# A change to a kernel

A Trainium2 kernel in raw Bass. Each change is traced through the code before it is run; then its result is given, and at the end why.

## The inputs

From the reference program:

~~~python
D_MODEL = 1024
BATCH = 1
SEQ = 1024
DEPTH = 2
DEC_BATCH = 8
DEC_SEQ = 8
PAST_LEN = 1024
PAGE_SIZE = 128
RWKV_HEADS = 12
RWKV_HS = 64
W_RWKV = RWKV_HEADS * RWKV_HS
LORA_W = 64
LORA_A = 64
LORA_V = 32
LNX_EPS = 64e-5
SHIFT_FIRST = 3 * W_RWKV + LORA_W + LORA_A
SHIFT_REST = SHIFT_FIRST + LORA_V
DIFF_HEADS = 6
DIFF_HD = 64
W_DIFF = DIFF_HEADS * 2 * DIFF_HD
MEM_TOKENS = 256
MEM_HEADS = 4
MEM_HD = 64
W_MEM = MEM_HEADS * MEM_HD
MIX = W_RWKV + W_MEM
ROPE_THETA = 10000.0
Q_BLOCK = 128
NORM_EPS = 1e-6
NEG_INF = -1e30
kernel_name = "yoco_rwkv7_diffattn_mem_decoder_step"
~~~

The reference program's inputs, by name, type and shape:

~~~text
x_prompt: float32 [1, 1024, 1024]
x_sample: float32 [8, 8, 1024]
mem_prompt: float32 [1, 256, 1024]
state_wkv: float32 [1, 8, 12, 64, 64]
state_shift: float32 [1, 8, 1024]
cache_k: float32 [80, 128, 6, 2, 64]
cache_v: float32 [80, 128, 6, 128]
cache_mem_k: float32 [2, 8, 256, 4, 64]
cache_mem_v: float32 [2, 8, 256, 4, 64]
page_table: int32 [8, 8]
norm_g: float32 [2, 1024]
a_w_in_first: float32 [1024, 3712]
a_mu_first: float32 [2432]
a_w_in_rest: float32 [0, 1024, 3744]
a_mu_rest: float32 [0, 2464]
a_w0: float32 [1, 768]
a_w_up: float32 [1, 64, 768]
a_a0: float32 [1, 768]
a_a_up: float32 [1, 64, 768]
a_v0: float32 [0, 768]
a_v_up: float32 [0, 32, 768]
a_k_k: float32 [1, 768]
a_k_a: float32 [1, 768]
a_r_k: float32 [1, 768]
a_lnx_g: float32 [1, 768]
a_lnx_b: float32 [1, 768]
kv_norm_g: float32 [1024]
kv_w: float32 [1024, 1536]
kv_k_g: float32 [64]
b_w_in: float32 [1, 1024, 2048]
b_q_g: float32 [1, 64]
b_lam: float32 [1, 4, 64]
b_subln_g: float32 [1, 128]
mem_norm_g: float32 [2, 1024]
mem_w_kv: float32 [2, 1024, 512]
mem_k_g: float32 [2, 64]
mem_q_g: float32 [2, 64]
w_out: float32 [2, 1024, 1024]
~~~

## The kernel

This version passes the check below. Parts that the changes do not touch are left out, as marked.

~~~python
import math
from contextlib import ExitStack
import numpy as np
import concourse.bass as bass
from concourse import mybir
F32 = mybir.dt.float32
I32 = mybir.dt.int32
ALU = mybir.AluOpType
ACT = mybir.ActivationFunctionType
X = mybir.AxisListType.X
P = 128
D = 1024
KC = D // P
SEQ = 1024
NT = SEQ // P
B = 8
TS = 8
NS = B * TS
TT = SEQ + NS
TX = TT + B
NTILE = NT + 1
# ... lines 22 to 25 left out
DH = 6
PAGES = 8
MEMT = 256
# ... lines 29 to 35 left out
def rows_of(n):
    return P if n < NT else NS
def make_constants():
    t = np.arange(P)
    parts, at = {}, 0
# ... lines 41 to 46 left out
        parts[name] = (at, a.shape[1])
# ... lines 48 to 52 left out
    early = at
# ... lines 54 to 77 left out
    half = 32
# ... lines 79 to 86 left out
    cuts = [0, early, late, at]
# ... lines 88 to 102 left out
for _name, _w in (("lnx_g", 768), ("lnx_b", 768), ("k_g", 64), ("q_g", 64), ("subln", 128), ("lam", 256),
# ... lines 104 to 108 left out
class Chain:
    def __init__(self, eng, sem):
        self.eng, self.sem, self.n = eng, sem, 0
    def __call__(self, ins):
        self.n += 1
        ins.then_inc(self.sem, 1)
# ... lines 115 to 121 stand in the diff
    def __enter__(self):
        self.ctx = ExitStack()
        self.signals = []
        return self
    def __exit__(self, *a):
        self.ctx.__exit__(*a)
        if a[0] is None:
            self.nc.clear_and_free_semaphores(self.signals)
            self.nc.all_engine_barrier()
    def sb(self, name, shape, dt=F32):
        return self.ctx.enter_context(self.nc.sbuf_tensor(f"{self.name}_{name}", shape, dt))
    def sem(self, name):
        if "stored" in name:
            return STORE_SIGNALS[f"{self.name}_{name}"]
        self.signals.append(self.nc.alloc_semaphore(f"{self.name}_{name}"))
        return self.signals[-1]
    def sems(self, names):
        return [self.sem(x) for x in names.split()]
    def block(self):
        return self.ctx.enter_context(self.nc.Block())
def bcast(ap, shape):
    return ap.broadcast_to(shape)
def load_tensors(nc, name, pairs, fills=()):
    with Stage(nc, name) as st:
        loaded, filled = st.sems("loaded filled")
        block = st.block()
        @block.sync
        def _(sp):
            for dst, src in pairs:
                sp.dma_start(dst, src).then_inc(loaded, 16)
            sp.wait_ge(loaded, 16 * len(pairs))
        if fills:
            @block.vector
            def _(dve):
                for dst, value in fills:
                    nc.vector.memset(dst, value).then_inc(filled, 1)
# ... lines 158 to 169 left out
def project(pe, wide, base, w, xT, width=TX, k_outer=False):
# ... lines 171 to 175 left out
def front(nc, i, mem, base, vecs, eps, masks, rows, x_sb, xT, wide, bank, omu, lora, up, rw_w, mkT, mv, spare, spare2, out_k, out_v, shifts):
    FIRST = 5
    GROUPED = [range(0, FIRST), range(FIRST, NTILE)]
    with Stage(nc, "front") as st:
# ... lines 180 to 197 left out
        x_loaded = [st.sem(f"x_loaded{n}") for n in range(NTILE)]
        w_loaded = [st.sem(f"w_loaded{layer}") for layer in range(2)]
# ... lines 200 to 207 left out
        block = st.block()
        last = NS + B
        ident = const_view([base], "ident")
# ... lines 211 to 302 left out
        def _(act):
# ... lines 304 to 314 left out
            def out(n):
                act.wait_ge(turned, 2 * n + 1)
                c = last if n == NT else P
                nc.scalar.copy(xT[:, 0:4, n * P:n * P + c],
                               ring(2 * n).rearrange("p (k t) -> p k t", k=4)[:, :, 0:c]).then_inc(act_out, 1)
# ... lines 320 to 355 left out
            for j, (a, b) in enumerate(COLS):
                ps, mu = wide[:, LEAD + a:LEAD + b], vec(vecs, "mu", 18)
                act.wait_ge(lora_mm, j + 1)
                if j < 2:
                    ins = nc.scalar.activation(prev[:, 1 + a:1 + b], ps, ACT.Copy, scale=mu)
                else:
                    nc.scalar.activation(prev[:, 1 + a:1 + SEQ], ps[:, 0:SEQ - a], ACT.Copy, scale=mu)
                    nc.scalar.activation(prev_s[:, :, 1:TS + 1], ps[:, SEQ - a:TT - a].rearrange("p (b t) -> p b t", b=B), ACT.Copy, scale=mu)
                    ins = nc.scalar.activation(prev_s[:, :, 0], ps[:, TT - a:TX - a], ACT.Copy, scale=mu)
# ... lines 365 to 374 left out
        def _(pool):
            pool.wait_ge(mxg0_ready, 1)
            nc.gpsimd.tensor_tensor(mxT[:, :, :], mxT[:, :, :], bcast(vec(vecs, "memg1").unsqueeze(2), [P, KC, MEMT]),
                                    ALU.mult).then_inc(mxg1_ready, 1)
        @block.vector
        def _(dve):
# ... lines 381 to 385 left out
            def out(n):
                dve.wait_ge(turned, 2 * n + 2)
                c = last if n == NT else P
                nc.vector.tensor_copy(xT[:, 4:8, n * P:n * P + c],
                                      ring(2 * n + 1).rearrange("p (k t) -> p k t", k=4)[:, :, 0:c]).then_inc(dve_out, 1)
            def sums(layer):
# ... lines 392 to 436 left out
            for j, (a, b) in enumerate(COLS):
# ... lines 438 to 440 left out
                ins = nc.vector.scalar_tensor_tensor(out=lora[:, a:e], in0=ps[:, 0:e - a], scalar=omu_, in1=prev[:, a:e], op0=ALU.mult,
                                                     op1=ALU.add)
                if j == 2:
                    ins = nc.vector.scalar_tensor_tensor(out=lora[:, SEQ:TT].rearrange("p (b t) -> p b t", b=B),
# ... lines 445 to 447 left out
CH = 64
NCHUNK = TT // CH
NPC = NCHUNK - 1
# ... lines 451 to 475 left out
def rwkv_pairs(nc, w_in, state_d, new_state_p, new_state_s, const, vecs, rows, omu, xT, wide, bank, lora, up, w, mq, y_m, y_last, y_d):
    ident = const_view(const, "ident")
# ... lines 478 to 480 left out
    half = [slice(0, HS), slice(HS, P)]
    with Stage(nc, "rwkv") as st:
# ... lines 483 to 494 left out
        mm_ = st.sb("mm", [P, NCHUNK, CH])
# ... lines 496 to 514 left out
        w_loaded = [st.sem(f"w_loaded{i}") for i in range(2)]
# ... lines 516 to 527 left out
        block = st.block()
# ... lines 529 to 533 left out
        JOBS = "KRVG"
# ... lines 535 to 605 left out
        def _(pe):
            def turned(out, src, d):
# ... lines 608 to 618 left out
            def projection_part(q, x):
# ... lines 620 to 624 left out
                if kind in JOBS:
                    load = JOBS.index(kind)
# ... lines 627 to 981 left out
        def _(dve):
# ... lines 983 to 1090 left out
            for p in range(PAIRS):
# ... lines 1092 to 1128 left out
                for n in range(NPC):
# ... lines 1130 to 1147 left out
                    if n == 6:
                        dve.wait_ge(sas_mm, p + 1)
                        link(nc.vector.tensor_copy(sas_sb[:, :], bank[:, 2, HS:2 * HS]))
                        for c, t in ((0, sas_sb[:, :]), (1, v_tok[:, NPC, :])):
                            ins = nc.vector.tensor_tensor(expd[:, c, :, :], bcast(own_seq.unsqueeze(2), [P, B, HS]),
# ... lines 1153 to 1169 left out
def gates_and_queries(nc, name, w_d, chunks, xT, gain, vecs, mq_g, const, wide, mqT, gates):
    JOBS = [("q", 0), ("q", 1), ("g", 0), ("s", 0), ("s", 1), ("g", 1)]
    with Stage(nc, name) as st:
        w = st.sb("w", [P, 4, KC, P])
        sq = st.sb("sq", [P, 2, TT])
        w_loaded = [st.sem(f"w_loaded{i}") for i in range(4)]
        gained, ready, q_read, s_read, g_read, tanh_ready, sq_ready, rn_ready, done = st.sems(
            "gained ready q_read s_read g_read tanh_ready sq_ready rn_ready done")
        block = st.block()
# ... lines 1179 to 1181 left out
        def _(sp):
            for j, c in enumerate(chunks):
                sp.dma_start(w[:, j, :, :].rearrange("p k c -> p (k c)"), w_d[c]).then_inc(w_loaded[j], 16)
        @block.gpsimd
        def _(pool):
            for j in range(len(chunks)):
                pool.wait_ge(w_loaded[j], 16)
                nc.gpsimd.tensor_tensor(w[:, j], w[:, j], bcast(gain.unsqueeze(2), [P, KC, P]), ALU.mult).then_inc(gained, 1)
# ... lines 1190 to 1240 left out
class FirstSums:
    def __init__(self, nc, w_d, w, ys, y_d, y_r, h, h_load, bank):
        self.nc, self.w_d, self.w, self.ys, self.y_d, self.y_r, self.h, self.h_load, self.bank = nc, w_d, w, ys, y_d, y_r, h, h_load, bank
        self.units = [(half, n) for half in range(2) for n in range(NTILE)]
        self.parts = [(u, k) for u in range(len(self.units)) for k in range(len(ys))]
        blocks = 84
        cuts = [p * blocks // (3 * NT) for p in range(3 * NT + 1)] + [88, 93, 102, len(self.parts)]
        self.share = [range(cuts[p], cuts[p + 1]) for p in range(POINTS)]
    def begin(self, st):
        self.w_loaded = [st.sem(f"w_loaded{half}") for half in range(2)]
        self.y_loaded = [st.sem(f"y_loaded{part}") for part in range(2)]
        self.h_loaded = [st.sem(f"h_loaded{n}") for n in range(NTILE)]
        self.unit_mm, self.added = st.sems("unit_mm added")
    def loads(self, sp):
        nk = len(self.ys)
        w_src = self.w_d.rearrange("p (k c) -> p k c", k=KC)
        def rows_in(n):
            r = rows_of(n)
            src = self.h_load[1] if n == NT else self.h_load[0][n * P:(n + 1) * P, :]
# ... lines 1260 to 1274 left out
    def pe(self, pe, point):
        for x in self.share[point]:
            u, k = self.parts[x]
            half, n = self.units[u]
            r = rows_of(n)
            if k == 0:
                pe.wait_ge(self.w_loaded[half], 16)
                pe.wait_ge(self.y_loaded[n >= 4], 16)
                if u >= 2:
                    pe.wait_ge(self.added, u - 1)
            mm = pe.matmul(self.bank[0:r, 5 + 2 * (u % 2), :], self.ys[k][:, n * P:n * P + r],
                           self.w[:, k, half * 512:(half + 1) * 512], start=(k == 0), stop=(k == len(self.ys) - 1))
            if k == len(self.ys) - 1:
                mm.then_inc(self.unit_mm, 1)
    def act(self, act, point):
        pass
    def dve(self, dve, point):
        for x in self.share[point]:
            u, k = self.parts[x]
            if k < len(self.ys) - 1:
                continue
            half, n = self.units[u]
            r = rows_of(n)
            dve.wait_ge(self.unit_mm, u + 1)
            dve.wait_ge(self.h_loaded[n], 16)
            hh = self.h[0:r, n, half * 512:(half + 1) * 512]
            self.nc.vector.tensor_tensor(hh, hh, self.bank[0:r, 5 + 2 * (u % 2), :], ALU.add).then_inc(self.added, 1)
class PromptGates:
    def __init__(self, nc, w_d, chunks, w, gain, xT, gates, bank):
        self.nc, self.w_d, self.chunks, self.w, self.gain, self.xT, self.gates, self.bank = nc, w_d, chunks, w, gain, xT, gates, bank
        last = len(chunks) - 2
        self.units = [(c, j) for c in range(last) for j in range(3)] + [(c, j) for j in range(3) for c in (last, last + 1)]
        self.parts = [(u, k) for u in range(len(self.units)) for k in range(KC)]
        cuts = [p * len(self.parts) // (3 * NT) for p in range(3 * NT + 1)] + [len(self.parts)] * 4
        self.share = [range(cuts[p], cuts[p + 1]) for p in range(POINTS)]
# ... lines 1310 to 1314 left out
    def begin(self, st):
        self.w_loaded = [st.sem(f"w_loaded{n}") for n in range(2)]
        self.gained, self.unit_mm, self.tanh_ready, self.read = st.sems("gained unit_mm tanh_ready read")
# ... lines 1318 to 1331 left out
    def pe(self, pe, point):
        for x in self.share[point]:
            u, k = self.parts[x]
            c, a, b, out = self.piece(u)
            if k == 0:
                pe.wait_ge(self.gained, c + 1)
                if u >= 2:
                    pe.wait_ge(self.read, u - 1)
            mm = pe.matmul(out, self.w[:, c % 2, k, :], self.xT[:, k, a:b], start=(k == 0), stop=(k == KC - 1))
            if k == KC - 1:
                mm.then_inc(self.unit_mm, 1)
# ... lines 1343 to 1349 left out
    def dve(self, dve, point):
        for x in self.share[point]:
            u, k = self.parts[x]
            if k == KC - 1:
                c, a, b, ps = self.piece(u)
                g = self.gates[c][:, a:b]
                dve.wait_ge(self.tanh_ready, u + 1)
                self.nc.vector.scalar_tensor_tensor(out=g, in0=g, scalar=1.0, in1=ps, op0=ALU.add, op1=ALU.mult).then_inc(self.read, 1)
def memory_attention(nc, name, layer, mqT, mkT, mv, cmk, cmv, gates, const, ones, bank, between, scratch=None, ahead=()):
    ident = const_view(const, "ident")
    SC = HS ** -0.5
    with Stage(nc, name) as st:
# ... lines 1362 to 1385 left out
        block = st.block()
        @block.sync
        def _(sp):
            between.loads(sp)
            between.before_keys(sp)
            for c in range(2):
                sp.dma_start(kn[:, :, c, :], cmk[layer][:, c * P:(c + 1) * P, :].rearrange("b p d -> p b d")).then_inc(k_loaded, 16)
            between.before_values(sp)
            for c in range(2):
                sp.dma_start(vn[:, :, c, :], cmv[layer][:, c * P:(c + 1) * P, :].rearrange("b p d -> p b d")).then_inc(v_loaded, 16)
            for dst, src in ahead:
                sp.dma_start(dst, src).then_inc(ahead_loaded, 16)
            if ahead:
                sp.wait_ge(ahead_loaded, 16 * len(ahead))
        @block.gpsimd
        def _(pool):
            between.pool(pool)
        @block.tensor
        def _(pe):
# ... lines 1405 to 1425 left out
            for n in range(NT):
# ... lines 1427 to 1430 left out
                for part in range(2):
                    if 2 * n + part >= 1:
                        pe.wait_ge(pT_ready, 2 * n + part)
                    for i in range(4):
                        hh = 2 * part + i // 2
# ... lines 1436 to 1488 left out
        def _(act):
# ... lines 1490 to 1492 left out
            def exps(n):
# ... lines 1494 to 1496 left out
                for i in range(4):
                    ins = nc.scalar.activation(pr[:, n % 2, i, :], bank[:, 2 * (n % 2) + i // 2, (i % 2) * MEMT:(i % 2 + 1) * MEMT],
# ... lines 1499 to 1521 left out
        def _(dve):
# ... lines 1523 to 1561 left out
            for i in range(2):
                ins = nc.vector.tensor_scalar(dg[:, i * P:(i + 1) * P], ident[:, :], mxT[:, i:i + 1], None, ALU.mult)
# ... lines 1564 to 1581 left out
def weights_in(scratch):
    return scratch[:, :, :].rearrange("p k t -> p (k t)")[:, 0:KC * D].rearrange("p (k c) -> p k c", k=KC)
def last_sums_and_norm(nc, name, w, ys, h, xT, bank, ident, h_store):
# ... lines 1585 to 1587 left out
    with Stage(nc, name) as st:
# ... lines 1589 to 1592 left out
        cleared, unit_mm, added, rstd_ready, xn_ready, turned, act_out, dve_out, act_chain, stored = st.sems(
            "cleared unit_mm added rstd_ready xn_ready turned act_out dve_out act_chain stored")
        block = st.block()
# ... lines 1596 to 1598 left out
        def _(pool):
            for m, n in enumerate(ORDER):
                r = rows_of(n)
                pool.wait_ge(added, 2 * m + 2)
                pool.dma_start(h_store[1] if n == NT else h_store[0][n * P:(n + 1) * P, :], h[0:r, n, :]).then_inc(stored, 16)
            pool.wait_ge(stored, 16 * NTILE)
        @block.tensor
        def _(pe):
            def products(tiles):
                for n in tiles:
                    r = rows_of(n)
                    for half in range(2):
                        j = 2 * AT[n] + half
                        if j >= 4:
                            pe.wait_ge(added, j - 3)
# ... lines 1614 to 1616 left out
                        mm.then_inc(unit_mm, 1)
            def turns(tiles):
                for n in tiles:
                    m, r = AT[n], rows_of(n)
                    pe.wait_ge(xn_ready, m + 1)
                    for half in range(2):
# ... lines 1623 to 1627 left out
                        mm.then_inc(turned, 1)
# ... lines 1629 to 1634 left out
        def _(act):
            link = Chain(act, act_chain)
            def roots(tiles):
                for n in tiles:
                    m, r = AT[n], rows_of(n)
                    act.wait_ge(added, 2 * m + 2)
# ... lines 1641 to 1644 left out
            def out(tiles):
                for n in tiles:
                    m, r = AT[n], rows_of(n)
                    act.wait_ge(turned, 2 * m + 1)
                    nc.scalar.copy(xT[:, 0:4, n * P:n * P + r], ring(2 * m).rearrange("p (k t) -> p k t", k=4)[:, :, 0:r]).then_inc(act_out, 1)
# ... lines 1650 to 1656 left out
        def _(dve):
            def adds(tiles):
                for n in tiles:
                    r = rows_of(n)
                    for half in range(2):
                        j = 2 * AT[n] + half
                        dve.wait_ge(unit_mm, j + 1)
                        hh = h[0:r, n, half * 512:(half + 1) * 512]
                        nc.vector.tensor_tensor(hh, hh, bank[0:r, j % 4, :], ALU.add).then_inc(added, 1)
            def scales(g):
                dve.wait_ge(rstd_ready, g + 1)
                for n in GROUPED[g]:
                    m, r = AT[n], rows_of(n)
                    if m >= 3:
                        dve.wait_ge(turned, 2 * m - 4)
                    nc.vector.tensor_scalar(scaled[0:r, m % 3, :], h[0:r, n, :], rstd[0:r, m:m + 1], None, ALU.mult).then_inc(xn_ready, 1)
            def out(tiles):
                for n in tiles:
                    m, r = AT[n], rows_of(n)
                    dve.wait_ge(turned, 2 * m + 2)
                    nc.vector.tensor_copy(xT[:, 4:8, n * P:n * P + r],
                                          ring(2 * m + 1).rearrange("p (k t) -> p k t", k=4)[:, :, 0:r]).then_inc(dve_out, 1)
            nc.vector.memset(ss[:, :], 1.0).then_inc(cleared, 1)
            adds(GROUPED[0])
            for g in range(1, len(GROUPED)):
                adds(GROUPED[g])
                scales(g - 1)
# ... lines 1684 to 1731 stand in the diff
        w = st.sb("w", [P, 2, KC, W])
        raw = st.sb("raw", [P, NTILE, W])
        rot = st.sb("rot", [P, NTILE, W])
        sq = st.sb("sq", [P, 2, W])
        ss = st.sb("ss", [P, NTILE * 6])
        w_loaded = [st.sem(f"w_loaded{i}") for i in range(2)]
        (gained, mm_done, raw_ready, sq_ready, ss_ready, rs_ready, rot_ready, turned, turned_out, v_ready, k_stored,
         v_stored, zeroed, dve_chain, act_chain) = st.sems(
            "gained mm_done raw_ready sq_ready ss_ready rs_ready rot_ready turned turned_out v_ready k_stored "
            "v_stored zeroed dve_chain act_chain")
        block = st.block()
# ... lines 1743 to 1745 left out
        def _(sp):
            for i, (kind, half) in enumerate(GRP):
                src = q_w[half] if kind == "q" else kv_w[half + 2 * (kind == "v")]
                if i >= 2:
                    sp.wait_ge(mm_done, NTILE * (i - 1))
                sp.dma_start(w[:, i % 2, :, :].rearrange("p k c -> p (k c)"), src).then_inc(w_loaded[i % 2], 16)
        @block.gpsimd
        def _(pool):
            def gained_weights(i):
                kind = GRP[i][0]
                g = vec(vecs, "bg" if kind == "q" else "kvg")
                pool.wait_ge(w_loaded[i % 2], 16 * (i // 2 + 1))
# ... lines 1758 to 1760 left out
            for i, (kind, half) in enumerate(GRP):
                if i + 1 < len(GRP):
                    gained_weights(i + 1)
                for n in range(NTILE):
                    r = rows_of(n)
                    if kind == "v":
                        dst = v_out[1] if n == NT else v_out[0][n * P:(n + 1) * P, :]
                        pool.wait_ge(v_ready, NTILE * nv + n + 1)
                        pool.dma_start(dst[:, half * W:(half + 1) * W], V[0:r, n, half * W:(half + 1) * W]).then_inc(v_stored, 16)
                    elif kind == "k":
                        dst = k_out[1] if n == NT else k_out[0][n * P:(n + 1) * P, :]
                        if n == 0:
                            pool.wait_ge(rot_ready, nk + 1)
                        pool.dma_start(dst[:, half * W:(half + 1) * W], rot[0:r, n, :]).then_inc(k_stored, 16)
# ... lines 1775 to 1779 left out
        def _(pe):
            nn = 0
            def turn(g):
                pe.wait_ge(rot_ready, g + 1)
                for n in range(NTILE):
# ... lines 1785 to 1790 left out
                    mm.then_inc(turned, 1)
            for i in range(len(GRP)):
                pe.wait_ge(gained, i + 1)
                for n in range(NTILE):
# ... lines 1795 to 1801 left out
                    mm.then_inc(mm_done, 1)
# ... lines 1803 to 1807 left out
        def _(act):
            link = Chain(act, act_chain)
            nn = nv = 0
            def turn_out(g):
                dst, half = ((KT, 0), (KT, 1), (QT, 0), (QT, 1))[g]
# ... lines 1813 to 1882 left out
        block = st.block()
        lv = row(rows2, "lam").rearrange("p (a b d) -> p a b d", a=2, b=2)
        @block.vector
        def _(dve):
            link = Chain(dve, chain)
            link(nc.vector.tensor_tensor(prod[:, :, :], lv[:, :, 0, :], lv[:, :, 1, :], ALU.mult))
            nc.vector.tensor_reduce(two[:, :], prod[:, :, :], X, ALU.add).then_inc(summed, 1)
            dve.wait_ge(exp_ready, 1)
            link(nc.vector.tensor_tensor(lam[:, :], two[:, 1:2], two[:, 0:1], ALU.subtract))
            link(nc.vector.tensor_scalar(lam[:, :], lam[:, :], -LAM_INIT, None, ALU.add))
            link(nc.vector.tensor_scalar(subs[:, :], row(rows2, "subln"), 1.0 - LAM_INIT, None, ALU.mult))
        @block.scalar
        def _(act):
            act.wait_ge(summed, 1)
            nc.scalar.activation(two[:, :], two[:, :], ACT.Exp).then_inc(exp_ready, 1)
def prompt_attention(nc, KT, QT, V, lam, causal, ident, wide, bank, scratch):
# ... lines 1899 to 1902 left out
    with Stage(nc, "attn") as st:
# ... lines 1904 to 1913 left out
        block = st.block()
# ... lines 1915 to 1980 left out
        def _(act):
# ... lines 1982 to 1988 left out
            def out_small(m):
                h, i = small(m)
                act.wait_ge(os_mm, m + 1)
                nc.scalar.activation(QT[:, h, i * P:(i + 1) * P], bank[:, 7, 0:P], ACT.Copy, scale=invs[:, m % 2, 0:1]).then_inc(os_out, 1)
            exps(0, True)
            for m in range(M):
# ... lines 1995 to 2003 left out
                nc.scalar.activation(QT[:, h, i * P:(i + 1) * P], bank[:, 7, 0:P], ACT.Copy, scale=invb[:, m % 2, 0:1]).then_inc(ob_out, 1)
# ... lines 2005 to 2009 left out
        def _(pool):
            link = Chain(pool, pool_chain)
            def combine(p, ratio):
                link(nc.gpsimd.tensor_scalar(p[:, 1, :], p[:, 1, :], ratio[:, 0:1], None, ALU.mult))
                return nc.gpsimd.tensor_tensor(p[:, 0, :], p[:, 0, :], p[:, 1, :], ALU.add)
            for m in range(M):
                pool.wait_ge(ratiob_ready, m + 1)
                combine(prob_big(m)[:, :, 512:width(big(m))], ratiob).then_inc(rest_ready, 1)
                pool.wait_ge(ratios_ready, m + 1)
                combine(prob_small(m)[:, :, 0:width(small(m))], ratios).then_inc(small_ready, 1)
        @block.vector
        def _(dve):
# ... lines 2022 to 2035 left out
            for m in range(M):
# ... lines 2037 to 2040 left out
                nc.vector.scalar_tensor_tensor(out=p[:, 0, :], in0=p[:, 1, :], scalar=ratiob[:, 0:1], in1=p[:, 0, :], op0=ALU.mult,
                                               op1=ALU.add).then_inc(first_ready, 1)
                dve.wait_ge(exps_ready, 2 * m + 2)
                ratio_of(lss[:, m % 2, :], invs[:, m % 2, :], ratios).then_inc(ratios_ready, 1)
                if m + 1 < M:
                    maxima(m + 1, True)
                L = width(big(m))
                dve.wait_ge(rest_turned, m + 1)
# ... lines 2049 to 2061 stand in the diff
        def _(act):
            link = Chain(act, act_chain)
            for h in range(DH):
                if h >= 2:
                    act.wait_ge(ss_ready, h - 1)
                nc.scalar.activation(sq[:, h % 2, :, :], o(h), ACT.Square).then_inc(sq_ready, 1)
            act.wait_ge(ss_ready, DH)
            link(nc.scalar.activation(ss[:, :], ss[:, :], ACT.Ln, scale=1.0 / P, bias=eps_tile(nc)[:, 0:1]))
            nc.scalar.activation(ss[:, :], ss[:, :], ACT.Exp, scale=-0.5).then_inc(rs_ready, 1)
        @block.vector
        def _(dve):
            link = Chain(dve, dve_chain)
            def gated(j):
                h, half = divmod(j, 2)
                dve.wait_ge(turned, j + 1)
                y = gates[:, h, half * 512:(half + 1) * 512]
                nc.vector.scalar_tensor_tensor(out=y, in0=bank[:, j % 8, :], scalar=0.5, in1=y, op0=ALU.mult,
                                               op1=ALU.mult).then_inc(y_ready, 1)
            for h in range(DH):
                dve.wait_ge(sq_ready, h + 1)
                nc.vector.tensor_reduce(ss[:, h * NT:(h + 1) * NT], sq[:, h % 2, :, :], X, ALU.add).then_inc(ss_ready, 1)
            dve.wait_ge(rs_ready, 1)
            for h in range(DH):
                link(nc.vector.tensor_tensor(o(h), o(h), bcast(ss[:, h * NT:(h + 1) * NT].unsqueeze(2), [P, NT, P]), ALU.mult))
                nc.vector.tensor_tensor(o(h), o(h), bcast(subs[:, :].unsqueeze(1), [P, NT, P]), ALU.mult).then_inc(on_ready, 1)
# ... lines 2087 to 2089 left out
            gated(2 * DH - 2)
            gated(2 * DH - 1)
        @block.tensor
        def _(pe):
            for j in range(2 * DH):
                h, half = divmod(j, 2)
                pe.wait_ge(on_ready, h + 1)
                if j >= 8:
                    pe.wait_ge(y_ready, j - 7)
                for i in range(4):
# ... lines 2100 to 2106 stand in the diff
    QG = 32
    WC = 4 * TS
    flat = scratch[:, :, :].rearrange("p k t -> p (k t)")
    KR, VR = 6, 10
    NPG = B * PAGES
    isc, join, own8 = (const_view(const, x) for x in ("isc", "join", "own8"))
    with Stage(nc, "samp") as st:
# ... lines 2114 to 2116 left out
        probs = flat[0:R, at + 1536:at + 1536 + PAGES * P]
# ... lines 2118 to 2120 left out
        weights = spare[:, :, :].rearrange("p k t -> p (k t)")[:, 0:(PAGES + 1) * DH * WC].rearrange("p (g h x) -> p g h x", g=PAGES + 1, h=DH)
        queries = flat[:, at + 2560:at + 2560 + 2 * DH * QG].rearrange("p (r g j z x) -> p r g j z x", r=2, g=2, j=H3, z=2)
        new_probs = st.sb("new_probs", [R, NS])
        joined = st.sb("joined", [R, W])
        mx = st.sb("mx", [R, 2])
        ls = st.sb("ls", [R, 2])
        coef = st.sb("coef", [R, 1])
        ss = st.sb("ss", [P, 4])
        pages = st.sb("pages", [1, NPG], I32)
# ... lines 2130 to 2138 stand in the diff
        w_of = bank[:, 6, 0:(PAGES + 1) * W].rearrange("p (g h t) -> p g h t", g=PAGES + 1, h=DH)
        out_of = bank[:, 2, :]
        @block.sync
        def _(sp):
            sp.dma_start(pages[:, :], pages_d).then_inc(pages_loaded, 16)
            sp.wait_ge(pages_loaded, 16)
            for g in range(NPG):
                page = sp.value_load(pages[0:1, g:g + 1], min_val=0, max_val=cache_k.shape[0] - 1)
# ... lines 2147 to 2152 stand in the diff
            for g in range(NPG):
                page = pool.value_load(pages[0:1, g:g + 1], min_val=0, max_val=cache_k.shape[0] - 1)
                if g >= VR:
                    pool.wait_ge(v_used, g - VR + 1)
                pool.dma_start(vp[:, g % VR, :], cache_v[bass.ds(page, 1), :, :].rearrange("a p c -> p (a c)")).then_inc(v_loaded[g % VR], 16)
        @block.tensor
        def _(pe):
            def turn(j):
# ... lines 2161 to 2165 left out
                for i in range(H3):
                    mm = pe.transpose(bank[:, 4 + half, i * P:(i + 1) * P], kp[:, g % KR, (H3 * half + i) * P:(H3 * half + i + 1) * P],
                                      ident[:, :])
                mm.then_inc(turned, 1)
# ... lines 2170 to 2190 left out
            def turn_weights(b):
                pe.wait_ge(join_ready, b + 1)
                for pg in range(PAGES):
                    pe.matmul(bank[:, 6, pg * W:(pg + 1) * W], probs[:, pg * P:(pg + 1) * P], joined[:, :], start=True, stop=True)
                pe.matmul(bank[0:NS, 6, PAGES * W:(PAGES + 1) * W], new_probs[:, :], joined[:, :], start=True, stop=True).then_inc(w_mm, 1)
            def values(b):
                def out(h):
                    at = (h // 4 * 2 + b // 4) * P
                    return out_of[h % 4 * WC:(h % 4 + 1) * WC, at:at + P]
                pe.wait_ge(w_ready, b + 1)
                for pg in range(PAGES):
                    g = b * PAGES + pg
                    pe.wait_ge(v_loaded[g % VR], 16 * (g // VR + 1))
                    for h in range(DH):
                        mm = pe.matmul(out(h), weights[:, pg, h, :], vp[:, g % VR, h * P:(h + 1) * P], start=False, stop=False)
                    mm.then_inc(v_used, 1)
                for h in range(DH):
# ... lines 2208 to 2214 stand in the diff
                    turn(2 * g)
# ... lines 2216 to 2221 stand in the diff
                    values(b - 1)
                turn_weights(b)
            values(B - 1)
            pe.wait_ge(o_ready, 1)
# ... lines 2226 to 2231 stand in the diff
            for b in range(B):
                for pg in range(PAGES):
                    g = b * PAGES + pg
                    act.wait_ge(turned, 2 * g + 1)
                    if g >= 2:
# ... lines 2237 to 2243 left out
            nc.scalar.activation(squares, out_of, ACT.Square).then_inc(sq_ready, 1)
            act.wait_ge(ss_ready, 1)
            link(nc.scalar.activation(ss[:, :], ss[:, :], ACT.Ln, scale=1.0 / P, bias=eps_tile(nc)[:, 0:1]))
            nc.scalar.activation(ss[:, :], ss[:, :], ACT.Exp, scale=-0.5).then_inc(rs_ready, 1)
        @block.vector
        def _(dve):
# ... lines 2250 to 2253 left out
            link(nc.vector.scalar_tensor_tensor(out=coef[:, :], in0=isc[0:R, 1:2], scalar=lam[0:R, 0:1], in1=isc[0:R, 0:1],
                                                op0=ALU.mult, op1=ALU.add))
            def fill_queries(b):
                for c in range(2):
                    d = slice(c * HS, (c + 1) * HS)
                    for g in range(2):
                        link(nc.vector.tensor_copy(queries[d, b % 2, g, :, g, c * TS:(c + 1) * TS],
                                                   QT[d, H3 * g:H3 * (g + 1), SEQ + b * TS:SEQ + (b + 1) * TS]))
                dve.sem_inc(q_ready, 1)
            fill_queries(0)
            for b in range(B):
                before = slice((b - 1) * TS, b * TS)
                for pg in range(PAGES):
                    g = b * PAGES + pg
                    dve.wait_ge(turned, 2 * g + 2)
# ... lines 2269 to 2274 stand in the diff
                link(nc.vector.tensor_tensor(new_of, new_of, own8[0:R, :], ALU.add))
                nc.vector.tensor_reduce(mx[:, 0:1], scores_of, X, ALU.max)
                link(nc.vector.tensor_reduce(mx[:, 1:2], new_of, X, ALU.max))
                if b >= 1:
                    link(nc.vector.memset(new_probs[:, before], 0.0))
                link(nc.vector.tensor_tensor(mx[:, 0:1], mx[:, 0:1], mx[:, 1:2], ALU.max))
                nc.vector.tensor_scalar(mx[:, 0:1], mx[:, 0:1], -1.0, None, ALU.mult).then_inc(mx_ready, 1)
                dve.wait_ge(exp_ready, b + 1)
                link(nc.vector.tensor_tensor(ls[:, 0:1], ls[:, 0:1], ls[:, 1:2], ALU.add))
# ... lines 2284 to 2286 left out
                if b >= 1:
                    dve.wait_ge(o_mm, b)
                    nc.vector.memset(weights[:, :, :, (b - 1) % 4 * TS:((b - 1) % 4 + 1) * TS], 0.0)
                dve.wait_ge(w_mm, b + 1)
                mine = slice(b % 4 * TS, (b % 4 + 1) * TS)
                link(nc.vector.tensor_copy(weights[:, 0:PAGES, :, mine], w_of[:, 0:PAGES]))
                nc.vector.tensor_copy(weights[0:NS, PAGES, :, mine], w_of[0:NS, PAGES]).then_inc(w_ready, 1)
            dve.wait_ge(sq_ready, 1)
            nc.vector.tensor_reduce(ss[:, :], squares.rearrange("p (s e) -> p s e", s=4), X, ALU.add).then_inc(ss_ready, 1)
            dve.wait_ge(rs_ready, 1)
            o = normed.rearrange("p (s e) -> p s e", s=4)
            link(nc.vector.tensor_tensor(o, out_of.rearrange("p (s e) -> p s e", s=4), bcast(ss[:, :].unsqueeze(2), [P, 4, P]), ALU.mult))
            nc.vector.tensor_tensor(o, o, bcast(subs[:, :].unsqueeze(1), [P, 4, P]), ALU.mult).then_inc(o_ready, 1)
            dve.wait_ge(o_turned, 1)
            for s, heads in ((0, 4), (1, 2)):
                for part in range(2):
                    y = gates[:, 4 * s:4 * s + heads, SEQ + part * WC:SEQ + (part + 1) * WC]
# ... lines 2304 to 2309 stand in the diff
            return ctx.enter_context(nc.sbuf_tensor(name, shape, dt))
        psum = ctx.enter_context(nc.psum_tensor("psum", [P, 4096], F32))
        wide = psum[:, :]
        bank = psum[:, :].rearrange("p (b c) -> p b c", b=8)
        for name in STORES:
            STORE_SIGNALS[name] = nc.alloc_semaphore(name)
# ... lines 2316 to 2319 left out
        ident = const_view([base], "ident")
        (y_p, y_s, st_p, sh_p, k_p, v_p, mk_p, mv_p, st_s, sh_s, k_s, v_s) = outs
        i = ins
        y_d = nc.dram_tensor("gated", (P, KC, TT), F32).ap()
        xT = sb("xT", [P, KC, TX])
        mkT = sb("mkT", [P, 2, 2, MEMT])
        mv = sb("mv", [P, 2, 2, MEMT])
        mq = sb("mq", [P, 2, TT])
        y_m = sb("y_m", [P, 2, TT])
        y_last = sb("y_last", [P, TT])
        with ExitStack() as c2:
            lora = c2.enter_context(nc.sbuf_tensor("lora", [P, TT], F32))
            up = c2.enter_context(nc.sbuf_tensor("up", [P, 6 * P], F32))
            omu = c2.enter_context(nc.sbuf_tensor("omu", [P, 19], F32))
            masks = c2.enter_context(nc.sbuf_tensor("masks", [P, _CONST[1].shape[1]], F32))
            rows = c2.enter_context(nc.sbuf_tensor("rows", [P, NROW // 2], F32))
            const = [base, masks]
# ... lines 2337 to 2342 left out
        const = [base, None, late]
        rows2 = sb("rows2", [P, NROW2])
        ones = sb("ones", [P, P])
        h_d = nc.dram_tensor("residual", (TT, D), F32).ap()
        h_tiles = (h_d[0:SEQ, :], h_d[SEQ:TT, :])
        with ExitStack() as c1:
            y_r = c1.enter_context(nc.sbuf_tensor("y_r", [P, 5, TT], F32))
            h = c1.enter_context(nc.sbuf_tensor("h0", [P, NTILE, D], F32))
            w2 = c1.enter_context(nc.sbuf_tensor("w2", [P, 2, D], F32))
            first = FirstSums(nc, i["w_out"][0], weights_in(xT), [y_r[:, k, :] for k in range(5)] + [y_last[:, :]], y_d, y_r, h,
                              (i["x_p"], i["x_s"]), bank)
            memory_attention(nc, "mem0", 0, mq, mkT, mv, i["cmk"], i["cmv"], y_m, const, ones, bank, first,
                             ahead=[(w2[:, :, :].rearrange("p k c -> p (k c)"), i["w_out"][0][:, 6 * D:8 * D]),
                                    (late[:, :], i["const2"]), (rows2[:, :], i["rows2"].partition_broadcast(P))])
            last_sums_and_norm(nc, "out0", w2, [y_m[:, k, :] for k in range(2)], h, xT, bank, ident, h_tiles)
        KT = sb("KT", [P, DH, TT])
        QT = sb("QT", [P, DH, TT])
        V = sb("V", [P, NTILE, 768])
        keys_values_queries(nc, i["kv_w"], i["b_q"], vecs, rows2, const, ident, xT, bank, KT, QT, V, (k_p, k_s), (v_p, v_s))
        yT = sb("yT1", [P, 6, TT])
        y = [yT[:, k, :] for k in range(6)] + [y_m[:, k, :] for k in range(2)]
        lam = sb("lam", [P, 1])
        subs = sb("subs", [P, P])
        lambda_row(nc, rows2, lam, subs)
        gates_and_queries(nc, "gq1", i["b_in"], [0, 1, 8, 9], xT, vec(vecs, "bg"), vecs, vec(vecs, "mq1"), const, wide, mq, y[6:8])
        with nc.sbuf_tensor("gate_w", [P, 2, KC, P], F32) as gate_w:
# ... lines 2369 to 2378 stand in the diff
           (2, 1, MEMT, 4, 64), (2, 1, MEMT, 4, 64), (1, B, HEADS, HS, HS), (1, B, D), (B, TS, 6, 2, 64), (B, TS, 6, 128)]
def _chunks(w, width):
    k, c = w.shape
    return np.ascontiguousarray(w.reshape(KC, P, c // width, width).transpose(2, 1, 0, 3)).reshape(c // width, P, KC * width)
def _layout(a):
# ... lines 2384 to 2406 left out
def kernel(**inputs):
# ... lines 2408 to 2410 left out
    arrays, ins = {}, {}
    for name, a in _layout(inputs).items():
        a = np.ascontiguousarray(a)
        arrays[f"in_{name}"] = a
        ins[name] = nc.dram_tensor(f"in_{name}", a.shape, mybir.dt.from_np(a.dtype), kind="ExternalInput").ap()
# ... lines 2416 to 2419 left out
~~~

## The check

Each version is built for the chip and then run in the instruction-level simulator with its race detector on. The run must end, and the outputs must be finite and agree with the reference within bounds. A version can fail by a data race, a semaphore race, a deadlock, NaN or inf, wrong values, a read of memory that it has not written, or a refusal by the build. The simulator fills memory that was never written with NaN and refuses most reads of bytes that still belong to an earlier tile.

## Change 1, to the kernel above

~~~diff
--- before.py
+++ after.py
@@ -115,7 +115,7 @@
         self.eng.wait_ge(self.sem, self.n)
 STORE_SIGNALS = {}
 STORES = ("front_shift_stored front_kv_stored rwkv_stored rwkv_y_stored out0_stored kvq_k_stored kvq_v_stored "
-          "out1_stored").split()
+          "samp_stored").split()
 class Stage:
     def __init__(self, nc, name):
         self.nc, self.name = nc, name
@@ -1684,48 +1684,6 @@
                 out(GROUPED[g - 1])
             scales(len(GROUPED) - 1)
             out(GROUPED[-1])
-def out_project(nc, name, w_d, yT, h, bank, scratch, h_load, h_store):
-    with Stage(nc, name) as st:
-        w = weights_in(scratch)
-        w_loaded, mm_done, added, stored = st.sems("w_loaded mm_done added stored")
-        h_loaded = [st.sem(f"h_loaded{n}") for n in range(NTILE)]
-        block = st.block()
-        @block.sync
-        def _(sp):
-            for half in range(2):
-                sp.dma_start(w[:, 4 * half:4 * half + 4, :].rearrange("p k c -> p (k c)"),
-                             w_d[:, 4 * half * D:4 * (half + 1) * D]).then_inc(w_loaded, 16)
-            for n in range(NTILE):
-                r = rows_of(n)
-                sp.dma_start(h[n][0:r, :], h_load[1] if n == NT else h_load[0][n * P:(n + 1) * P, :]).then_inc(h_loaded[n], 16)
-        @block.gpsimd
-        def _(pool):
-            for n in range(NTILE):
-                r = rows_of(n)
-                pool.wait_ge(added, 2 * n + 2)
-                pool.dma_start(h_store[1] if n == NT else h_store[0][n * P:(n + 1) * P, :], h[n][0:r, :]).then_inc(stored, 16)
-            pool.wait_ge(stored, 16 * NTILE)
-        @block.tensor
-        def _(pe):
-            pe.wait_ge(w_loaded, 32)
-            for j in range(2 * NTILE):
-                n, half = j // 2, j % 2
-                if j >= 8:
-                    pe.wait_ge(added, j - 7)
-                r = rows_of(n)
-                for k in range(KC):
-                    mm = pe.matmul(bank[0:r, j % 8, :], yT[k][:, n * P:n * P + r], w[:, k, half * 512:(half + 1) * 512],
-                                   start=(k == 0), stop=(k == KC - 1))
-                mm.then_inc(mm_done, 1)
-        @block.vector
-        def _(dve):
-            for j in range(2 * NTILE):
-                n, half = j // 2, j % 2
-                r = rows_of(n)
-                dve.wait_ge(mm_done, j + 1)
-                dve.wait_ge(h_loaded[n], 16)
-                hh = h[n][0:r, half * 512:(half + 1) * 512]
-                nc.vector.tensor_tensor(hh, hh, bank[0:r, j % 8, :], ALU.add).then_inc(added, 1)
 def keys_values_queries(nc, kv_w, q_w, vecs, rows2, const, ident, xT, bank, KT, QT, V, k_out, v_out):
     W = 384
     with Stage(nc, "kvq") as st:
@@ -2049,13 +2007,18 @@
                 nc.vector.tensor_copy(wT_big[:, 512:L], bank[:, 6, 0:L - 512]).then_inc(rest_out, 1)
                 if m + 1 < M:
                     maxima(m + 1, False)
-def prompt_outputs(nc, QT, subs, gates, ident, bank):
+def prompt_outputs(nc, QT, subs, gates, ident, bank, ahead):
     with Stage(nc, "attno") as st:
         sq = st.sb("sq", [P, 2, NT, P])
         ss = st.sb("ss", [P, DH * NT])
-        sq_ready, ss_ready, rs_ready, on_ready, turned, y_ready, dve_chain, act_chain = st.sems(
-            "sq_ready ss_ready rs_ready on_ready turned y_ready dve_chain act_chain")
+        sq_ready, ss_ready, rs_ready, on_ready, turned, y_ready, ahead_loaded, dve_chain, act_chain = st.sems(
+            "sq_ready ss_ready rs_ready on_ready turned y_ready ahead_loaded dve_chain act_chain")
         block = st.block()
+        @block.sync
+        def _(sp):
+            for dst, src in ahead:
+                sp.dma_start(dst, src).then_inc(ahead_loaded, 16)
+            sp.wait_ge(ahead_loaded, 16 * len(ahead))
         def o(h):
             return QT[:, h, 0:SEQ].rearrange("p (n e) -> p n e", n=NT)
         @block.scalar
@@ -2100,7 +2063,80 @@
                     n = 4 * half + i
                     mm = pe.transpose(bank[:, j % 8, i * P:(i + 1) * P], QT[:, h, n * P:(n + 1) * P], ident[:, :])
                 mm.then_inc(turned, 1)
-def sample_attention(nc, pages_d, cache_k, cache_v, KT, QT, V, lam, subs, gates, const, ident, bank, wide, scratch, spare):
+class PromptSums:
+    def __init__(self, nc, w, ys, h, h_last, h_load, h_store, early, bank):
+        self.nc, self.w, self.ys, self.h, self.h_last, self.h_load, self.h_store, self.early, self.bank = (
+            nc, w, ys, h, h_last, h_load, h_store, early, bank)
+        self.units = [(n, half) for n in range(NT) for half in range(2)]
+        self.parts = [(u, k) for u in range(len(self.units)) for k in range(KC)]
+        count = B * PAGES
+        cuts = [g * len(self.parts) // count for g in range(count + 1)]
+        self.share = [range(cuts[g], cuts[g + 1]) for g in range(count)]
+    def begin(self, st):
+        self.h_loaded = {n: st.sem(f"h_loaded{n}") for n in range(self.early, NTILE)}
+        self.unit_mm, self.added, self.last_mm, self.last_added, self.stored = st.sems("unit_mm added last_mm last_added stored")
+    def out(self, u):
+        return self.bank[:, 3 + 4 * (u % 2), :]
+    def load(self, sp, n):
+        sp.dma_start(self.h[n], self.h_load[0][n * P:(n + 1) * P, :]).then_inc(self.h_loaded[n], 16)
+    def load_last(self, sp):
+        for half in range(2):
+            sp.dma_start(self.h_last[half * NS:(half + 1) * NS, :], self.h_load[1][:, half * 512:(half + 1) * 512]).then_inc(
+                self.h_loaded[NT], 16)
+    def store(self, sp, n):
+        sp.wait_ge(self.added, 2 * n + 2)
+        sp.dma_start(self.h_store[0][n * P:(n + 1) * P, :], self.h[n]).then_inc(self.stored, 16)
+    def page(self, sp, g):
+        if g % 8 == 2 and self.early + g // 8 < NT:
+            self.load(sp, self.early + g // 8)
+        if g == 60:
+            self.load_last(sp)
+        if g % 8 == 7 and g >= 15:
+            self.store(sp, (g - 15) // 8)
+    def finish(self, sp):
+        for n in range((B * PAGES - 1 - 15) // 8 + 1, NT):
+            self.store(sp, n)
+        sp.wait_ge(self.last_added, 1)
+        for half in range(2):
+            sp.dma_start(self.h_store[1][:, half * 512:(half + 1) * 512], self.h_last[half * NS:(half + 1) * NS, :]).then_inc(self.stored, 16)
+        sp.wait_ge(self.stored, 16 * (NT + 2))
+    def pe(self, pe, g):
+        for x in self.share[g]:
+            u, k = self.parts[x]
+            n, half = self.units[u]
+            if k == 0 and u >= 2:
+                pe.wait_ge(self.added, u - 1)
+            mm = pe.matmul(self.out(u), self.ys[k][:, n * P:(n + 1) * P], self.w[k][:, half * 512:(half + 1) * 512],
+                           start=(k == 0), stop=(k == KC - 1))
+            if k == KC - 1:
+                mm.then_inc(self.unit_mm, 1)
+    def dve(self, dve, g):
+        for x in self.share[g]:
+            u, k = self.parts[x]
+            if k == KC - 1:
+                n, half = self.units[u]
+                dve.wait_ge(self.unit_mm, u + 1)
+                if n >= self.early:
+                    dve.wait_ge(self.h_loaded[n], 16)
+                hh = self.h[n][:, half * 512:(half + 1) * 512]
+                self.nc.vector.tensor_tensor(hh, hh, self.out(u), ALU.add).then_inc(self.added, 1)
+    def pe_last(self, pe, y_ready):
+        pe.wait_ge(self.added, len(self.units))
+        for k in list(range(DH, KC)) + list(range(DH)):
+            if k == 0:
+                pe.wait_ge(y_ready, 1)
+            for half in range(2):
+                mm = pe.matmul(self.bank[half * NS:(half + 1) * NS, 3 + 4 * half, :], self.ys[k][:, SEQ:TT],
+                               self.w[k][:, half * 512:(half + 1) * 512], start=(k == DH), stop=(k == DH - 1))
+        mm.then_inc(self.last_mm, 1)
+    def dve_last(self, dve):
+        dve.wait_ge(self.last_mm, 1)
+        dve.wait_ge(self.h_loaded[NT], 32)
+        for half in range(2):
+            hh = self.h_last[half * NS:(half + 1) * NS, :]
+            ins = self.nc.vector.tensor_tensor(hh, hh, self.bank[half * NS:(half + 1) * NS, 3 + 4 * half, :], ALU.add)
+        ins.then_inc(self.last_added, 1)
+def sample_attention(nc, pages_d, cache_k, cache_v, KT, QT, V, lam, subs, gates, const, ident, bank, wide, scratch, spare, between):
     R = DH * 2 * TS
     W = DH * TS
     H3 = 3
@@ -2130,9 +2166,10 @@
         k_loaded = [st.sem(f"k_loaded{i}") for i in range(KR)]
         v_loaded = [st.sem(f"v_loaded{i}") for i in range(VR)]
         (pages_loaded, q_ready, turned, act_out, dve_out, k_used, s_mm, mx_ready, exp_ready, join_ready, w_mm, w_ready, o_mm,
-         sq_ready, ss_ready, rs_ready, o_ready, o_turned, v_used, dve_chain, act_chain) = st.sems(
+         sq_ready, ss_ready, rs_ready, o_ready, o_turned, y_ready, v_used, dve_chain, act_chain) = st.sems(
             "pages_loaded q_ready turned act_out dve_out k_used s_mm mx_ready exp_ready join_ready w_mm w_ready o_mm "
-            "sq_ready ss_ready rs_ready o_ready o_turned v_used dve_chain act_chain")
+            "sq_ready ss_ready rs_ready o_ready o_turned y_ready v_used dve_chain act_chain")
+        between.begin(st)
         block = st.block()
         scores_of = wide[0:R, 0:PAGES * P]
         new_of = bank[0:R, 6, PAGES * W + W:PAGES * W + W + TS]
@@ -2147,6 +2184,8 @@
                 if g >= KR:
                     sp.wait_ge(turned, 2 * (g - KR + 1))
                 sp.dma_start(kp[:, g % KR, :], cache_k[bass.ds(page, 1), :, :].rearrange("a p c -> p (a c)")).then_inc(k_loaded[g % KR], 16)
+                between.page(sp, g)
+            between.finish(sp)
         @block.gpsimd
         def _(pool):
             pool.wait_ge(pages_loaded, 16)
@@ -2208,7 +2247,7 @@
                     mm = pe.matmul(out(h), weights[0:NS, PAGES, h, :], V[0:NS, NT, h * P:(h + 1) * P], start=False, stop=(b == B - 1 and h >= 2))
                 mm.then_inc(o_mm, 1)
             pe.wait_ge(q_ready, 1)
-            pe.matmul(out_of, weights[:, 0, 0:4, :].rearrange("p h x -> p (h x)"), KT[:, 0, 0:512], start=True, stop=False)
+            pe.matmul(out_of, weights[:, 0, 0:4, :].rearrange("p h x -> p (h x)"), KT[:, DH - 1, 0:512], start=True, stop=False)
             for b in range(B):
                 for pg in range(PAGES):
                     g = b * PAGES + pg
@@ -2216,6 +2255,7 @@
                     turn(2 * g + 1)
                     if pg:
                         scores(g - 1)
+                    between.pe(pe, g)
                 scores(b * PAGES + PAGES - 1)
                 new_scores(b)
                 if b >= 1:
@@ -2226,6 +2266,7 @@
             for i in range(4):
                 mm = pe.transpose(bank[:, 4, i * P:(i + 1) * P], normed[:, i * P:(i + 1) * P], ident[:, :])
             mm.then_inc(o_turned, 1)
+            between.pe_last(pe, y_ready)
         @block.scalar
         def _(act):
             link = Chain(act, act_chain)
@@ -2269,6 +2310,7 @@
                     if g >= 2:
                         dve.wait_ge(k_used, g - 1)
                     nc.vector.tensor_copy(kT[:, g % 2, 1, :], bank[:, 5, 0:H3 * P]).then_inc(dve_out, 1)
+                    between.dve(dve, g)
                 if b + 1 < B:
                     fill_queries(b + 1)
                 dve.wait_ge(s_mm, b + 1)
@@ -2304,6 +2346,8 @@
                     i = 2 * s + part
                     link(nc.vector.scalar_tensor_tensor(out=y, in0=bank[:, 4, i * P:i * P + heads * WC].rearrange("p (h t) -> p h t", h=heads),
                                                         scalar=0.5, in1=y, op0=ALU.mult, op1=ALU.mult))
+            dve.sem_inc(y_ready, 1)
+            between.dve_last(dve)
 def build(nc, ins, outs):
     with ExitStack() as ctx:
         def sb(name, shape, dt=F32):
@@ -2369,10 +2413,14 @@
             prompt = PromptGates(nc, i["b_in"], list(range(2, 8)), gate_w, vec(vecs, "bg"), xT, y, bank)
             memory_attention(nc, "mem1", 1, mq, mkT, mv, i["cmk"], i["cmv"], y_m, const, ones, bank, prompt, xT)
         prompt_attention(nc, KT, QT, V, lam, const_view(const, "causal"), ident, wide, bank, xT)
-        sample_attention(nc, i["pages"], i["cache_k"], i["cache_v"], KT, QT, V, lam, subs, yT, const, ident, bank, wide, xT, mq)
-        prompt_outputs(nc, QT, subs, yT, ident, bank)
-        h_rows = [t[:, :, :].rearrange("p k t -> p (k t)")[:, n * D:(n + 1) * D] for t, count in ((KT, 6), (QT, 3)) for n in range(count)]
-        out_project(nc, "out1", i["w_out"][1], y, h_rows, bank, xT, h_tiles, (y_p, y_s))
+        dead_v = V[:, 0:NT, :].rearrange("p n c -> p (n c)")
+        w_rows = [dead_v[:, k * D:(k + 1) * D] for k in range(6)] + [KT[:, k, 0:D] for k in (3, 4)]
+        h_rows = [KT[:, n, 0:D] for n in range(3)] + [QT[:, n, 0:D] for n in range(5)]
+        prompt_outputs(nc, QT, subs, yT, ident, bank,
+                       ahead=[(w_rows[k], i["w_out"][1][:, k * D:(k + 1) * D]) for k in range(KC)] +
+                       [(h_rows[n], h_tiles[0][n * P:(n + 1) * P, :]) for n in range(3)])
+        sums = PromptSums(nc, w_rows, y, h_rows, QT[:, DH - 1, 0:512], h_tiles, (y_p, y_s), 3, bank)
+        sample_attention(nc, i["pages"], i["cache_k"], i["cache_v"], KT, QT, V, lam, subs, yT, const, ident, bank, wide, xT, mq, sums)
 _OUTS = [(SEQ, D), (NS, D), (HEADS, HS, HS), (1, D), (SEQ, 768), (SEQ, 768), (2, MEMT, 256), (2, MEMT, 256),
          (B, HEADS, HS, HS), (B, D), (NS, 768), (NS, 768)]
 _SHAPES = [(1, SEQ, D), (B, TS, D), (1, 1, HEADS, HS, HS), (1, 1, D), (1, SEQ, 6, 2, 64), (1, SEQ, 6, 128),
~~~

### Trace

1. Hunks in order.
- `STORES`: `out1_stored` becomes `samp_stored`.
- `out_project` is removed with its stage, its Pool stores and its semaphores.
- `prompt_outputs`: new `ahead` list, new `ahead_loaded`, new SP block.
- `PromptSums`: banks 3 and 7; `h_loaded3..8`, `unit_mm`, `added`, `last_mm`, `last_added`, `stored`.
- `sample_attention`: parameter `between`, new `y_ready`, calls in SP, PE and DVE; the opening matmul reads `KT[:, DH - 1, 0:512]` instead of `KT[:, 0, 0:512]`.
- `build`: `prompt_outputs` now precedes `sample_attention`; weights live in V and KT, residual rows in KT and QT.

2. Names. `begin` calls `st.sems("... stored")` in stage "samp", so the lookup is `STORE_SIGNALS["samp_stored"]`, which the new `STORES` holds. No other new name contains "stored". The attno tuple has 9 names and 9 strings, in the same order. In samp, `y_ready` sits between `o_turned` and `v_used` in both lists. `h_loaded` has keys 3 to 8 from `range(self.early, NTILE)`, and the class asks only for n >= 3 and NT=8. Closed.

3. Shapes of the new views. `dead_v` is V[:, 0:8, :], contiguous, 8*768 = 6144 = 6*1024 columns, so `w_rows` 0..5 fit exactly and row NT of V is untouched. `w_rows` 6, 7 are KT 3 and 4; `h_rows` are KT 0..2 and QT 0..4, eight in all. `h_last` is QT 5, columns 0:512. KT 5 belongs to nobody, which is where the opening matmul now reads. All views are disjoint. No SBUF allocation grows.

4. Are V or KT still needed when `ahead` overwrites them? The prompt attention stage is over, and its exit ends in `all_engine_barrier`. `prompt_outputs` reads QT, `subs`, `gates` and its own tiles, never V or KT. Samp reads `V[0:NS, NT, ...]` and, in the printed lines, KT only at head 5; `new_scores` is left out, and its sample keys would be the columns from SEQ on. The `v_out` stores also read V; their waits at the end of the kvq Pool block are in left-out lines, so that point rests on them. The load itself ends with `sp.wait_ge(ahead_loaded, 16 * len(ahead))`, 11 DMAs, 176. Only the full total is awaited, so the warning about DMAs sharing a semaphore does not bite.

5. Is the residual in DRAM complete? `last_sums_and_norm` ends with `pool.wait_ge(stored, 16 * NTILE)`, so `h_d` has landed before any later load.

6. Does the swap lose QT data? attno transposes QT 0..5 at columns 0:SEQ and ends. Samp then loads into QT 0..4, columns 0:1024, and QT 5, columns 0:512. `fill_queries` reads QT only from SEQ on, so queries survive. attno writes `gates` columns 0:1024, which the sums read; samp's DVE writes columns from SEQ on. The prompt sums' PE reads at `n * P:(n + 1) * P` end at 1024. Disjoint.

7. Sums by hand. There are 128 parts over 64 pages, 2 a page. Page 0: unit 0, k=0,1. Page 3: k=6,7 with stop, `unit_mm`=1. Unit u starts at page 4u and ends at 4u+3. Page 8: unit 2, bank 3 again, waits `added`>=1, the DVE add of page 3. Page 63 ends unit 15, and `added` becomes 16. Banks alternate 3, 7. The printed samp users are banks 0-1 (scores), 2 (`out_of`), 4-5 (turns), 6 (weights and `new_of`, to column 440). No printed line uses 3 or 7. An open group in bank 3 is not disturbed by `start` elsewhere, since the Trainium skill's PSUM page limits the clear to the output's own bank.

8. Can PE and DVE block each other? DVE at page g copies bank 5 first and then enters `between.dve`, which of PE's work waits only on matmuls issued in PE page g. Those need `added` from page 4u-5 or earlier. PE page g+1 may need DVE's page g copy, made before that wait. At page 63, DVE waits `unit_mm` 16, issued before `scores(63)`, `values` and `turn_weights`. No cycle.

9. Can SP stall the key loads for ever? Loads of h occur at g=2,10,18,26,34 for n=3..7; g=42 gives n=8 and is refused by `< NT`. h[3] is needed by DVE at page 27. Stores occur at g=15,23,...,63 for n=0..6. At g=15 the wait is `added`>=2, from DVE page 7; key pages 0..15 are already issued. At g=63, n=6 waits 14, from page 55. `finish` starts at 48//8+1 = 7, stores tile 7 after 16, then waits `last_added`. Stores total 8+2 = 10, matching `16 * (NT + 2)`. Closed.

10. Residual ordering. DVE waits `h_loaded[n]` for n >= 3, one DMA each, value 16. Tiles 0..2 came in attno. `load_last` is two DMAs on `h_loaded[NT]`, awaited at 32. A store reads `h[n]` after both halves are added, and nothing writes that row later.

11. Last tile. `pe_last` waits `added`>=16, so both banks have been evacuated. k runs 6,7,0..5; `start` at 6, `stop` at 5, for each half. Half 0 writes partitions 0:64 of bank 3, half 1 writes 64:128 of bank 7, with lhsT of 64 columns: legal starts, one bank each. k=0 waits `y_ready`, raised by `dve.sem_inc` after the last `link`, whose wait has drained the gated writes; the increment therefore does not rest on issue order. k=6,7 read `y_m`, finished in mem1. `last_mm` rides on the final matmul; TensorE matmuls complete in program order per the Trainium skill's TensorE page, so half 0 is finished too.

12. `dve_last`: one SBUF and one PSUM input, same partitions, 512 columns. Only the second add carries `last_added`, yet SP stores both halves. Is the first add complete? They are two DVE instructions on a strict FIFO queue, and the second's completion follows the first's. The printed `mx` reductions use one signal for a pair in the same way. The first half is thus covered unless the checker is stricter than that form.

13. Opening matmul: its `weights` operand is prepared before `q_ready` in a left-out part, and KT 5 holds finite prompt keys. Had it stayed on KT 0, it would read a residual row; even then only as a multiplicand. Closed by the disjointness in step 3.

14. Removed block: its waits on `w_loaded`, `h_loaded`, `mm_done` and `stored` all had only its own users; xT is no longer the weight buffer, so samp may use it as scratch throughout.

15. Weighing. No fault was found. The riskiest new access is the load over V and KT during attno, closed by the barrier that ends the attn stage and by the `ahead_loaded` wait. Remaining risk lies in left-out samp lines that might touch banks 3 or 7 or dead V and KT columns. The forecast is a pass.

Verdict before the run: it passes the check (chance of passing: 88 in 100).

### Result

The version passed the check. It also gave the right result on a Trainium2 chip.

## Why change 1 passed

A near version deadlocked:

~~~text
DeadlockException: Deadlock detected!
simulate(): machine quiescent with 5 timeline(s) still parked — deadlock:
  Core 0: SP is stuck at I-22221 (UnconditionalBranch, just after kernel.py:2101): samp_stored (Sem107) is 144 and must be >= 160. Everything found on this core that adds to it has run; SP I-18612 (DMACopy, kernel.py:2101) is the last in program order.
  Core 0: PL is stuck at I-22235 (EventSemaphore, just before kernel.py:129): barrier_Pool_Activation_PE_DVE_SP_gather (Sem96) is 3 and must be >= 4. SP I-22232 (Drain, just after kernel.py:2101) would add 1, but comes 1 instruction after I-22221, where SP is stuck; 4 more instructions would add to it.
[cut]
~~~

From that version to this one:

~~~diff
--- before.py
+++ after.py
@@ -2092,5 +2092,5 @@
         if g == 60:
             self.load_last(sp)
-        if g % 8 == 7 and g >= 16:
+        if g % 8 == 7 and g >= 15:
             self.store(sp, (g - 15) // 8)
     def finish(self, sp):
~~~

The count that could most easily break is the store count in `PromptSums`. The final wait is `sp.wait_ge(self.stored, 16 * (NT + 2))`, 160, so ten DMAs must increment `stored`.

In this version `g % 8 == 7 and g >= 15` holds at g = 15, 23, 31, 39, 47, 55, 63. With `(g - 15) // 8` that stores tiles 0 to 6. `finish` starts at `(B * PAGES - 1 - 15) // 8 + 1` = 7 and stores tile 7, and the two halves of `h_last` follow: 7 + 1 + 2 = 10.

The near version had `g >= 16`. It drops g = 15 and therefore tile 0, while `finish` still starts at 7. Nine stores give 144, and the message reads "samp_stored (Sem107) is 144 and must be >= 160", with everything that adds to it already run. The Pool line at the barrier is a consequence, because SP's Drain comes after its stuck branch.

The deciding rule comes from the code and the DMA page: each DMA here adds 16, so a final wait meant to cover them all must equal 16 times the DMAs issued on its semaphore.

The early stores cannot block the keys. At g = 15 the wait is `added` >= 2, reached at DVE page 7, and at g = 63 it is 14, reached at page 55.

The trace in hindsight. The forecast was right. Step 9 decided it: stores at g = 15 to 63 for tiles 0 to 6, `finish` from 7, 8 + 2 = 10 stores against 160. The near run confirms that count by missing exactly one. Step 4 (the V stores' waits), step 7 (banks 3 and 7 in unprinted samp lines), step 13 (the filling of `weights`) and `new_scores` rested on left-out lines. The pass settles for the simulator that none of them races or reads unwritten bytes in this version, and the right result on the chip agrees. The pair of adds under one `last_added` in step 12 was accepted by the checker too.

To carry over. When stores are issued partly inside a paced loop and partly in a closing function, list the loop indices that pass the condition, join them to the closing range, and compare 16 times the total with the final wait.
